# A change to a kernel

A Trainium2 kernel in Tile. Each change is traced through the code before it is run; then its result is given, and at the end why.

## The inputs

From the reference program:

~~~python
D_MODEL = 1024
BATCH = 1
SEQ = 256
DEPTH = 2
GRID_W = 64
CTX_LEN = 256
EPS = 1e-6
N_DIR = 2
D_CONV = D_MODEL // 4
D_MLSTM = D_MODEL // 2
D_LRU = D_MODEL // 4
D_MIX = D_CONV + D_MLSTM + D_LRU
CONV_WIDTH = 31
MLSTM_HEADS = 4
MLSTM_HD = D_MLSTM // MLSTM_HEADS
MLSTM_CHUNK = 128
LRU_HEADS = 4
LRU_BW = D_LRU // LRU_HEADS
LRU_CONV_WIDTH = 4
LRU_C = 8.0
SPLITS = (D_CONV, D_CONV, D_MLSTM, D_MLSTM, D_MLSTM, D_MLSTM,
          N_DIR * MLSTM_HEADS, N_DIR * MLSTM_HEADS, D_LRU, D_LRU)
IN_COLS = sum(SPLITS)
N_GROUPS = 4
EXPERTS_PER_GROUP = 4
N_EXPERTS = N_GROUPS * EXPERTS_PER_GROUP
TOP_K = 2
D_EXPERT = 512
kernel_name = 'hybrid_conv_mlstm_rglru_hmoe_dit'
~~~

The reference program's inputs, by name, type and shape:

~~~text
x: float32 [1, 256, 1024]
c: float32 [1, 1024]
ctx: float32 [1, 256, 1024]
c_ctx: float32 [1024]
w_mod: float32 [2, 1024, 6144]
b_mod: float32 [2, 6144]
norm1_g: float32 [2, 1024]
norm2_g: float32 [2, 1024]
w_in: float32 [2, 1024, 3088]
conv_w: float32 [2, 31, 256]
conv_b: float32 [2, 256]
conv_ln_g: float32 [2, 256]
conv_ln_b: float32 [2, 256]
mlstm_b_i: float32 [2, 2, 4]
mlstm_b_f: float32 [2, 2, 4]
mlstm_norm_g: float32 [2, 512]
lru_conv_w: float32 [2, 2, 4, 256]
lru_conv_b: float32 [2, 2, 256]
lru_w_a: float32 [2, 2, 4, 64, 64]
lru_b_a: float32 [2, 2, 256]
lru_w_x: float32 [2, 2, 4, 64, 64]
lru_b_x: float32 [2, 2, 256]
lru_lambda: float32 [2, 2, 256]
w_out: float32 [2, 1024, 1024]
w_rg: float32 [2, 1024, 4]
b_rg: float32 [2, 4]
w_re: float32 [2, 1024, 16]
b_re: float32 [2, 16]
w_gate: float32 [2, 16, 1024, 512]
w_up: float32 [2, 16, 1024, 512]
w_down: float32 [2, 16, 512, 1024]
final_g: float32 [1024]
~~~

## The kernel

This version passes the check below. Parts that the changes do not touch are left out, as marked.

~~~python
from contextlib import ExitStack
import concourse.bass as bass
import concourse.tile as tile
from concourse import mybir
from concourse._compat import with_exitstack
F32 = mybir.dt.float32
F32R = mybir.dt.float32r
I32 = mybir.dt.int32
AF = mybir.ActivationFunctionType
OP = mybir.AluOpType
AX = mybir.AxisListType
P = 128
D = 1024
KC = 8
NE = 16
EPS = 1e-6
BIG = 1e30
DH = 128
NTAP = 31
C_IDENT, C_MB0, C_MB1, C_TRI0, C_TRI1, C_STRICT, C_IOTA = [128 * i for i in range(7)]
C_MISC = 128 * 7
NCONST = C_MISC + 32
RING = 7
OVER = 3
NPE = 1
BP = (2, 3)
ENGS = [mybir.EngineType.PE, mybir.EngineType.Activation, mybir.EngineType.DVE]
RING2 = (2, 4)
START = {mybir.EngineType.Activation, mybir.EngineType.DVE, mybir.EngineType.Pool, mybir.EngineType.SP}
LOE = ((0, 1), (0, 1), (0, 1), (0, 1))
ORDER = [4 * g + j for j in range(4) for g in (0, 2, 1, 3)]
@with_exitstack
def hybrid_kernel(ctx, tc, x, c, cx, c_ctx, w_mod, b_mod, norm1_g, norm2_g, w_in, conv_w, conv_b, conv_ln_g,
# ... lines 34 to 37 left out
    V, S, G, T = nc.vector, nc.scalar, nc.gpsimd, nc.tensor
    keep = ctx.enter_context(tc.tile_pool(name="keep", bufs=1))
    ring = ctx.enter_context(tc.tile_pool(name="ring", bufs=RING))
    dram = ctx.enter_context(tc.tile_pool(name="dram", bufs=1, space=bass.MemoryType.DRAM))
    box = {}
    def show(name, ap):
        if dbg is not None and name in dbg:
            nc.sync.dma_start(dbg[name], ap)
    Yd = dram.tile([NE - NPE, P, D], F32, name="Yd", tag="Yd")
    cnt = [0]
    def bank(shape=(P, 512)):
        cnt[0] += 1
        return box["ps"].tile(list(shape), F32, tag="ps", name=f"ps{cnt[0]}", bufs=box["nps"])
    def kt(shape, dt=F32, name=None, tag=None, bufs=1):
        return keep.tile(list(shape), dt, name=name, tag=tag or name, bufs=bufs)
# ... lines 53 to 64 left out
    def halves(a):
        return a[0].rearrange("(i p) d -> p i d", p=P)
    def hload(a, name, tag, pool=None):
        t = (pool or keep).tile([P, 2, D], F32, name=name, tag=tag, bufs=1)
        nc.sync.dma_start(t, halves(a))
        return t
    def pair(tag, name, dt=F32):
        return [kt([P, 4, 512], dt, name=f"{name}{h}", tag=f"{tag}{h}") for h in "ab"]
# ... lines 73 to 75 left out
    def rows(a, s, **kw):
        return a.rearrange(s, **kw)
# ... lines 78 to 91 left out
    def load_rows(gi, eng):
        rt = box["rows"][:, gi]
        o = 0
        for name, ap in groups[gi]:
            n = ap.shape[0]
            eng.dma_start(rt[o:o + n, :], ap)
            col[name] = (gi, o, n)
            o += n
        rts.append((rt, o))
    def columns(gi):
        rt, o = rts[gi]
        pc = kt([P, o], name=f"pc{gi}")
        ps = bank()
        T.transpose(ps[:, :o], rt[:o, :], ident[:o, :o])
        V.tensor_copy(pc, ps[:, :o])
        for name, _ in groups[gi]:
            _, o0, n = col[name]
            col[name] = pc[:, o0:o0 + n]
    cS = kt([P, KC, 32], name="cS")
    V.memset(cS, 0.0)
    cwh = kt([P, 2 * NTAP * 2], name="cwh")
# ... lines 113 to 115 left out
    def first_columns():
        columns(0)
        S.activation(cS[:, :, 0], col["c"], AF.Silu)
        S.activation(cS[:, :, 1], col["cc"], AF.Silu)
    def other_columns():
        for gi in (2, 3):
            columns(gi)
        V.tensor_scalar(cwh, col["cw"], 0.5, None, op0=OP.mult)
        for name, t in halfs.items():
            V.tensor_scalar(t, col[name], 0.5, None, op0=OP.mult)
        lam = col["lam"]
        lsp = kt([P, 8], name="lsp")
        lt = kt([P, 8], name="lt")
        V.tensor_scalar(lt, lam, -1.0, 0.0, op0=OP.mult, op1=OP.max)
        V.scalar_tensor_tensor(lsp, lam, -1.0, lam, op0=OP.mult, op1=OP.min)
        S.activation(lsp, lsp, AF.Exp)
        S.activation(lsp, lsp, AF.Ln, bias=onec)
        V.tensor_tensor(lsp, lsp, lt, op=OP.add)
        V.tensor_scalar(scol, lsp, -4.0, None, op0=OP.mult)
        V.tensor_scalar(snh, lsp, 2.0, None, op0=OP.mult)
    bif, brt = [], []
    def load_biases():
        for l in range(2):
            t = kt([P, 16], name=f"bif{l}")
            nc.gpsimd.dma_start(t[:, 0:8], mlstm_b_i[l].rearrange("d h -> (d h)").partition_broadcast(P))
            nc.gpsimd.dma_start(t[:, 8:16], mlstm_b_f[l].rearrange("d h -> (d h)").partition_broadcast(P))
            bif.append(t)
            t = kt([P, 20], name=f"brt{l}")
            nc.gpsimd.dma_start(t[:, 0:4], b_rg[l].partition_broadcast(P))
            nc.gpsimd.dma_start(t[:, 4:20], b_re[l].partition_broadcast(P))
            brt.append(t)
    modc = [kt([P, 48, 2], name=f"modc{l}") for l in range(2)]
    s1 = [kt([P, KC, 2], name=f"s1_{l}") for l in range(2)]
    s2 = [kt([P, KC, 2], name=f"s2_{l}") for l in range(2)]
    wn = [0]
    def wtile(src, shape, pool=None):
        wn[0] += 1
        t = (pool or ring).tile(list(shape), F32, tag="w", name=f"w{wn[0]}")
        nc.sync.dma_start(t, src)
        return t
    def split(eng, hi, lo, raw):
        S.copy(hi, raw)
        eng.tensor_tensor(lo, raw, hi.bitcast(F32), op=OP.subtract)
    def wpair(w, a, lo=None):
        raw = wcols(w, a)
        wn[0] += 1
        return raw, *[(lo if p == "l" and lo is not None else None) or
                      ring.tile([P, KC, 256], F32R, tag="w", name=f"w{wn[0]}{p}") for p in "hl"]
    def whalf(raw, hi, lo, hf):
        sl = slice(4 * hf, 4 * hf + 4)
        split((V, G)[hf], hi[:, sl], lo[:, sl], raw[:, sl])
    def wsplit(w, a):
        r = wpair(w, a)
        for hf in range(2):
            whalf(*r, hf)
        return r[1:]
    def wcols(w, a, n=256):
        return wtile(w[:, a:a + n].rearrange("(k p) f -> p k f", p=P), [P, KC, n])
    def mod_ld(l, q):
        return [wcols(w_mod[l], q * 512 + hf * 256) for hf in range(2)]
    def mod_mm(l, q, tmp, ws=None):
        ps = bank()
        for hf in range(2):
            w = ws[hf] if ws else wcols(w_mod[l], q * 512 + hf * 256)
            for k in range(KC):
                j = k % 4
                T.matmul(ps[32 * j:32 * j + 32, hf * 256:hf * 256 + 256], cS[:, k, :], w[:, k, :],
                         start=(k < 4), stop=(k >= 4))
        mp = tmp.tile([P, 512], F32, tag="t2", name=f"mp{l}_{q}")
        S.copy(mp, ps)
        return mp
    def mod_fin(l, q, mp):
        ps2 = bank([P, 4, P])
        for f in range(4):
            T.transpose(ps2[:, f, :], mp[:, f * P:f * P + P], ident)
        mc = modc[l][:, 4 * q:4 * q + 4, :]
        V.tensor_reduce(mc, ps2.rearrange("p f (j m) -> p f m j", m=32)[:, :, 0:2, :], axis=AX.X, op=OP.add)
        b = col[f"bm{l}"][:, 4 * q:4 * q + 4]
        V.tensor_tensor(mc, mc, b.unsqueeze(2).to_broadcast([P, 4, 2]), op=OP.add)
    def mod_pair(l, q, tmp):
        mod_fin(l, q, mod_mm(l, q, tmp))
    def mod_scale(dst, l, ch, g, a=0, b=KC):
        for m in range(2):
            V.scalar_tensor_tensor(dst[l][:, a:b, m], modc[l][:, 8 * ch + a:8 * ch + b, m], 1.0,
                                   col[g][:, 8 * l + a:8 * l + b], op0=OP.add, op1=OP.mult)
    def gate_rows(l, ch, pool, tag, ms, bufs=1):
        g = {}
        for m in ms:
            t = pool.tile([P, D], F32, tag=tag, name=f"gr{l}_{ch}_{m}", bufs=bufs)
            for hf in range(2):
                ps = bank()
                for f in range(4):
                    k = 8 * ch + 4 * hf + f
                    T.transpose(ps[:, f * P:f * P + P], modc[l][:, k, m:m + 1].to_broadcast([P, P]), ident)
                S.copy(t[:, hf * 512:hf * 512 + 512], ps)
            g[m] = t
        return g
    def rstd_of(h, ss, junk, sq=None):
        if sq is None:
            for i in range(2):
                S.activation(junk[i], h[:, i, :], AF.Square, accum_out=ss[:, 0, i:i + 1])
        else:
            V.tensor_reduce(ss[:, 0, :], sq, axis=AX.X, op=OP.add)
        V.tensor_scalar(ss[:, 1, :], ss[:, 0, :], 1.0 / D, EPS, op0=OP.mult, op1=OP.add)
        G.tensor_tensor(ss[:, 2, :], ss[:, 1, :], mhalf[:, 0:2], op=OP.pow)
        return ss[:, 2]
    def norm_nat(h, xs, r):
        for i in range(2):
            V.tensor_scalar(xs[i], h[i], r[:, i:i + 1], None, op0=OP.mult)
        return xs
    def norm_t(xs, kp):
        ps = bank([P, 2, 2, P])
        for kk in range(2):
            k = 2 * kp + kk
            for i in range(2):
                T.transpose(ps[:, kk, i, :], xs[i][:, k * P:k * P + P], ident)
        return ps
    def norm_ev(ps, kp, m, l, sc, ch, dst, lo, c0, perm, tmp, tag="t2", eng=None, both=None):
        k2 = slice(2 * (kp % 2), 2 * (kp % 2) + 2)
        d = dst[kp // 2][:, k2, c0:c0 + 256]
        if lo is not None:
            cnt[0] += 1
            raw = tmp.tile([P, 2, 256], F32, tag, f"un{cnt[0]}")
# ... lines 239 to 241 left out
        def put(eng, t, kk):
            k = 2 * kp + kk
            o = t[:, kk].rearrange("p (w r) -> p r w", r=4) if perm else t[:, kk]
            if eng is S:
                S.activation(o, srcs[kk], AF.Identity, bias=modc[l][:, 8 * ch + k, m:m + 1],
                             scale=sc[l][:, k, m:m + 1])
            else:
                V.tensor_scalar(o, srcs[kk], sc[l][:, k, m:m + 1], modc[l][:, 8 * ch + k, m:m + 1],
                                op0=OP.mult, op1=OP.add)
# ... lines 251 to 257 left out
        else:
            both.append(([lambda kk=kk: put((S, V)[m], d, kk) for kk in range(2)],
                         [lambda kk=kk: put((V, S)[m], raw, kk) for kk in range(2)],
                         lambda: (eng or V).tensor_tensor(lo[kp // 2][:, k2, c0:c0 + 256], raw, d.bitcast(F32),
                                                          op=OP.subtract)))
            return
        if lo is not None:
            (eng or V).tensor_tensor(lo[kp // 2][:, k2, c0:c0 + 256], raw, d.bitcast(F32), op=OP.subtract)
    def norm_T(xs, m, l, sc, ch, dst, lo, c0, perm, tmp):
        for kp in range(4):
            norm_ev(norm_t(xs, kp), kp, m, l, sc, ch, dst, lo, c0, perm, tmp, eng=(V, G)[LOE[kp][m]])
    def thin0(ps, w, srcs, n, ks, last=True, first=True):
        for si, src in enumerate(srcs):
            for k in ks:
                j = k % 4
                T.matmul(ps[32 * j:32 * j + 32, :n], w[:, k, :], src[k // 4][:, k % 4, :n],
                         start=(first and si == 0 and k < 4), stop=(last and si == len(srcs) - 1 and k >= 4))
    def thin1(w, srcs, nt, tmp, name, ps=None):
        n = nt * P
        if ps is None:
            ps = bank()
            thin0(ps, w, srcs, n, range(KC))
        sb = tmp.tile([P, 512], F32, tag="t2", name=f"{name}s")
        S.copy(sb[:, :n], ps[:, :n])
        return sb
    def thin2(sb, nt):
        ps2 = bank([P, 4, P])
        for i in range(nt):
            T.transpose(ps2[:, i, :], sb[:, i * P:i * P + P], ident)
        return ps2.rearrange("p i (j m) -> p i m j", m=32)[:, 0:nt]
    def mixer(l, hs, fill):
        last = l == 1
        nseq = 1 if last else 2
        NO = 256 * nseq
        nto = 2 * nseq
        with tc.tile_pool(name=f"mx{l}", bufs=1, reuse_waits="tile") as mx, \
                tc.tile_pool(name=f"mp{l}", bufs=1, space=bass.MemoryType.PSUM, reuse_waits="tile") as mps:
            box["ps"], box["nps"] = mps, 8
            NB = {"t2": 4, "t4": 4, "q4": 6, "sm": 4}
            class tmp:
                @staticmethod
                def tile(shape, dt, tag, name, bufs=None):
                    return mx.tile(list(shape), dt, tag=tag, name=name, bufs=bufs or NB[tag])
            def t4(name, shape):
                return tmp.tile(shape, F32, "t4", f"{name}{l}")
            def q4(name, shape):
                return tmp.tile(shape, F32, "q4", f"{name}{l}")
            def t2(name, shape=(P, 512)):
                return tmp.tile(shape, F32, "t2", f"{name}{l}")
            def sm(name, shape, dt=F32, tag=None):
                return mx.tile(list(shape), dt, name=f"{name}{l}", tag=tag or name)
            def pump(n=1):
                for _ in range(n):
                    late = box.pop("late", None)
                    if fill:
                        box["late"] = fill.pop(0)(tmp)
                    if late:
                        late()
            ngh = sm("ngh", [P, 512])
            def ld_ngh():
                nc.sync.dma_start(ngh, mlstm_norm_g[l].partition_broadcast(P))
            def half_ngh():
                V.tensor_scalar(ngh, ngh, 0.5, None, op0=OP.mult)
            def thin_w():
                w = sm("w16", [P, KC, 32])
                V.memset(w, 0.0)
                nc.sync.dma_start(w[:, :, 0:16], w_in[l, :, 2560:2576].rearrange("(k p) e -> p k e", p=P))
                return w
            if l == 0:
# ... lines 327 to 331 left out
                for gi in (2, 3):
                    load_rows(gi, nc.gpsimd)
                load_biases()
                warm = sm("warm", [P, 1])
                S.activation(warm, onec, AF.Silu)
                mw = {0: mod_ld(0, 0)}
                xin = [hload(x, "xl", "hl"), hload(cx, "xc", "B", mx)]
                mw[2] = mod_ld(0, 2)
                w16 = thin_w()
                wx = wpair(w_in[l], 2576, sm("wxl", [P, KC, 256], F32R, tag="C"))
                for q in (1, 3):
                    mw[q] = mod_ld(0, q)
                wg = wpair(w_in[l], 256)
                nc.sync.dma_start(blob[:, P:], consts[:, P:])
                ld_ngh()
                first_columns()
                uh = pair("uT", f"uh{l}", F32R)
                ul = pair("uL", f"ul{l}", F32R)
                xs, pss = [], {}
                def into(m):
                    h = xin[m]
                    x2 = [t4(f"xs{m}{i}", [P, D]) for i in range(2)]
                    xs.append(norm_nat([h[:, i, :] for i in range(2)], x2, rstd_of(h, sm(f"ss{m}", [P, 3, 2]), x2)))
                def turn(kps):
                    for m in range(2):
                        for kp in kps:
                            pss[kp, m] = norm_t(xs[m], kp)
                def ev(kps):
                    both = []
                    for kp in kps:
                        for m in range(2):
                            norm_ev(pss[kp, m], kp, m, l, s1, 0, uh, ul, 256 * m, False, tmp, "q4", (V, G)[m], both)
                    for hi, _, _ in both:
                        for f in hi:
                            f()
                    for _, un, _ in both:
                        for f in un:
                            f()
                    for _, _, lo in both:
                        lo()
                def warm_up(n):
                    for _ in range(n):
                        T.matmul(wps[:, 0:P], ident, ident, start=True, stop=True)
# ... lines 375 to 377 left out
                wps = bank()
                warm_up(7)
                into(0)
                into(1)
                turn((0, 1))
                mp2 = mod_mm(0, 2, tmp, mw[2])
                warm_up(3)
                w0 = [wx[1:]]
                sl = slice(0, 4)
                V.tensor_copy(wx[1][:, sl], wx[0][:, sl])
                G.tensor_tensor(wx[2][:, sl], wx[0][:, sl], wx[1][:, sl].bitcast(F32), op=OP.subtract)
                mod_fin(0, 2, mp2)
                warm_up(6)
                mod_scale(s1, 0, 1, "n1", 0, 4)
                ev((0, 1))
                whalf(*wx, 1)
            else:
                uh, ul = box["u"]
                w16 = thin_w()
                w0 = box["w0"]
                ld_ngh()
                half_ngh()
            def U(u, k):
                return u[k // 4][:, k % 4, :]
            def zT(w, c0, n, ps=None, ks=range(KC), js=range(3)):
                if ps is None:
                    ps = bank()
                hi, lo = w
                for j in js:
                    a, b = ((hi, uh), (lo, uh), (hi, ul))[j]
                    for k in ks:
                        T.matmul(ps[:, :n], a[:, k, c0:c0 + P], U(b, k)[:, :n], start=(j == 0 and k == 0),
                                 stop=(j == 2 and k == KC - 1))
                return ps
            def znat(ws, i):
                ps = bank()
                for hp, (hi, lo) in enumerate(ws):
                    j = 0
                    for a, b in ((hi, uh), (lo, uh), (hi, ul)):
                        for k in range(KC):
                            T.matmul(ps[:, 256 * hp:256 * hp + 256], U(b, k)[:, i * P:i * P + P], a[:, k, :],
                                     start=(j == 0), stop=(j == 3 * KC - 1))
                            j += 1
                return ps
            u32 = [[t.bitcast(F32) for t in u] for u in (uh, ul)]
            gps, zps = None, [None] * 2
            if l == 0:
                zps = [bank() for _ in range(2)]
                gps = wps
                def z_part(ks, js):
                    for ch in range(2):
                        zT(w0[0], ch * P, 512, zps[ch], ks, js)
                lo4, hi4 = range(4), range(4, KC)
                z_part(lo4, (0, 1))
                mp1 = mod_mm(0, 1, tmp, mw[1])
                turn((2, 3))
                mod_fin(0, 1, mp1)
                other_columns()
                thin0(gps, w16, u32[:1], 512, lo4, False)
                mp3 = mod_mm(0, 3, tmp, mw[3])
                warm_up(0)
                mod_fin(0, 3, mp3)
                z_part(lo4, (2,))
                thin0(gps, w16, u32[1:], 512, lo4, False, False)
                mod_scale(s1, 0, 1, "n1", 4, KC)
                ev((2, 3))
                z_part(hi4, (0, 1))
                thin0(gps, w16, u32[:1], 512, hi4, False, False)
                for hf in range(2):
                    whalf(*wg, hf)
                half_ngh()
                z_part(hi4, (2,))
                thin0(gps, w16, u32[1:], 512, hi4, True, False)
                mn.__exit__(None, None, None)
            bd = sm("bd", [P, 2, 2, 2, P])
            V.memset(bd, 0.0)
            for wi, w in enumerate((lru_w_a, lru_w_x)):
                for e in range(2):
                    for d in range(2):
                        nc.sync.dma_start(bd[64 * e:64 * e + 64, wi, d, :, 64 * e:64 * e + 64],
                                          w[l, d].rearrange("(q e) i o -> e i q o", e=2)[e])
            AB = sm("AB", [P, 4, 64])
            Bn = sm("Bn", [P, 4, 8])
# ... lines 461 to 465 left out
            LT = sm("LT", [64, 4])
# ... lines 467 to 474 left out
            def gates1():
                gt["s"] = thin1(w16, u32, 4, tmp, f"g{l}", gps)
            def gates2():
                pg = thin2(gt["s"], 4)
                V.tensor_reduce(ig, pg[:, :, 0:16, :], axis=AX.X, op=OP.add)
                V.tensor_tensor(ig, ig, bif[l][:, None, :].to_broadcast([P, 4, 16]), op=OP.add)
                V.tensor_scalar(fm, ig[:, :, 8:16], 0.0, None, op0=OP.min)
                V.scalar_tensor_tensor(fe, ig[:, :, 8:16], -1.0, ig[:, :, 8:16], op0=OP.mult, op1=OP.min)
                S.activation(fe, fe, AF.Exp)
                S.activation(fe, fe, AF.Ln, bias=onec)
                for d in range(2):
                    V.tensor_tensor(Lf[:, :, 32 * d:32 * d + 4], fm[:, :, 4 * d:4 * d + 4],
                                    fe[:, :, 4 * d:4 * d + 4], op=OP.subtract)
# ... lines 488 to 501 left out
            def gates4():
                AT = t2("AT", (64, 4, P))
# ... lines 504 to 507 left out
                MT = t2("MT", (64, 4, P))
# ... lines 509 to 520 left out
            def gates5():
                pmn = bank([P, 4, 64])
                for i in range(4):
                    T.transpose(pmn[:, i, :], gt["MT"][:, i, :], ident[:64, :64])
                for d in range(2):
                    V.tensor_copy(Mn[:, :, 4 * d:4 * d + 4], pmn[:, :, 32 * d:32 * d + 4])
                V.tensor_tensor(emt, Mn, Bn, op=OP.add)
                S.activation(emt, emt, AF.Exp, scale=-1.0)
# ... lines 529 to 543 left out
            def lru_scan(ch):
# ... lines 545 to 556 left out
                V.scalar_tensor_tensor(th, th, 0.5, ti, op0=OP.mult, op1=OP.mult)
                lo, cxs = slice(0, 256), slice(256, 512)
                V.tensor_tensor_scan(xc[:, 0, cxs], aa[:, 0, cxs], th[:, 0, cxs], 0.0, op0=OP.mult, op1=OP.add)
                V.tensor_tensor_scan(xc[:, 0, lo], aa[:, 0, lo], th[:, 0, lo], xc[:, 0, 511:512],
                                     op0=OP.mult, op1=OP.add)
                V.tensor_tensor_scan(xc[:, 1, cxs][:, ::-1], aa[:, 1, cxs][:, ::-1], th[:, 1, cxs][:, ::-1], 0.0,
                                     op0=OP.mult, op1=OP.add)
                V.tensor_tensor_scan(xc[:, 1, lo][:, ::-1], aa[:, 1, lo][:, ::-1], th[:, 1, lo][:, ::-1],
                                     xc[:, 1, 256:257], op0=OP.mult, op1=OP.add)
                V.tensor_tensor(rh[:, ch, :], xc[:, 0, :NO], xc[:, 1, :NO], op=OP.add)
            cb = t4("cb", [P, 2, nseq, 286])
            G.memset(cb[:, :, :, 0:15], 0.0)
# ... lines 569 to 572 left out
            G.memset(xp[:, :, :, 259:262], 0.0)
            rh = t4("rh", [P, 2, NO])
            if last:
                qT = sm("qT", [P, 4, 256])
            else:
                qT = kt([P, 4, 512], name=f"qT{l}", tag="hl")
            kT = sm("kT", [P, 4, 512], tag="B")
            def z_x(wx):
                gates1()
                for ch in range(2):
                    ps = zps[ch] or zT(wx, ch * P, 512)
                    S.copy(xp[:, ch, :, 3:259], ps.rearrange("p (s t) -> p s t", s=2))
                    if last or ch == 0:
                        (gates2, gates3)[ch]()
                    lru_taps(ch)
            def z_conv(wv, wg, between):
                for ch in range(2):
                    pg = zT(wg, ch * P, NO)
                    tg = t2(f"tg{ch}")
                    S.activation(tg[:, :NO], pg[:, :NO], AF.Tanh, scale=0.5)
                    between[2 * ch]()
                    pv = zT(wv, ch * P, NO)
                    V.scalar_tensor_tensor(cb[:, ch, :, 15:271], tg[:, :NO].rearrange("p (s t) -> p s t", t=256), 1.0,
                                           pv[:, :NO].rearrange("p (s t) -> p s t", t=256), op0=OP.add, op1=OP.mult)
                    between[2 * ch + 1]()
            def z_qk(off, dst, n, scl, between):
                for hp in range(2):
                    w = wsplit(w_in[l], off + 256 * hp)
                    for hh in range(2):
                        ps = zT(w, hh * P, n)
                        S.activation(dst[:, 2 * hp + hh, :n], ps[:, :n], AF.Copy, scale=scl)
                        between[2 * hp + hh]()
                    pump()
            def none():
                pass
            chain = (gates4, lambda: lru_scan(0), gates5, lambda: lru_scan(1))
            if last:
                z_conv(w0[0], w0[1], (none,) * 4)
                z_x(wsplit(w_in[l], 2576))
                z_qk(512, qT, NO, DH ** -0.5, chain)
            else:
                z_x(w0[0])
                chain = (gates3, *chain)
                z_conv(wsplit(w_in[l], 0), wg[1:], chain[:4])
                z_qk(512, qT, NO, DH ** -0.5, (chain[4], none, none, none))
            z_qk(1024, kT, 512, 1.0, (none,) * 4)
            for ch in range(2):
                for j in range(NTAP):
                    wcol = cwh[:, (l * NTAP + j) * 2 + ch:(l * NTAP + j) * 2 + ch + 1]
                    src = cb[:, ch, :, j:j + 256]
                    if j == 0:
                        V.tensor_scalar(acc[:, ch], src, wcol, col["cb"][:, 2 * l + ch:2 * l + ch + 1],
                                        op0=OP.mult, op1=OP.add)
                    else:
                        V.scalar_tensor_tensor(acc[:, ch], src, wcol, acc[:, ch], op0=OP.mult, op1=OP.add)
            wr = kt([P, KC, 32], name=f"wr{l}", tag="wr")
            G.memset(wr, 0.0)
            nc.sync.dma_start(wr[:, :, 0:4], w_rg[l].rearrange("(k p) e -> p k e", p=P))
# ... lines 631 to 633 left out
            def st_tile(i):
                pS = bank([P, 4, P])
                for hd in range(4):
                    T.matmul(pS[:, hd, :], kT[:, hd, i * P:i * P + P], qT[:, hd, i * P:i * P + P],
                             start=True, stop=True)
                STs[i] = tmp.tile([P, 4, P], F32, "st", f"st{l}_{i}", 2)
                S.copy(STs[i], pS)
# ... lines 641 to 647 left out
            def chunk_a(n):
                X2_, kw2, qs2 = (q4(f"{s}{n}", [P, 2, 4, P]) if ok else None
                                 for s, ok in (("X", not last or n >= 2), ("kw", n < 3),
                                               ("qs", n > 0 and (not last or n >= 2))))
                for d in range(2):
                    i = orders[d][n]
                    outp = (i < 2) or not last
                    pM = bank([P, 4, P])
                    for hd in range(4):
                        T.transpose(pM[:, hd, :], Mn[:, i, 4 * d + hd:4 * d + hd + 1].to_broadcast([P, P]), ident)
                    e = P - 1 if d == 0 else 0
                    nx = tmp.tile([P, 16], F32, "nx", f"nx{l}_{n}_{d}", 6)
# ... lines 660 to 676 left out
                    if outp:
                        X = X2_[:, d]
# ... lines 679 to 690 left out
            def chunk_b(n):
                for d in range(2):
                    i, outp, nx, kw, X, qs = ch_[n, d]
                    Cd = Cs[d]
                    if outp:
                        dn = tmp.tile([P, 8], F32, "dn", f"dn{l}_{n}_{d}", 4)
# ... lines 697 to 719 left out
                    if outp:
# ... lines 721 to 723 left out
                        for hd in range(4):
                            src = nums[hd // 2][:, hd % 2, 0:P]
                            o = hacc[:, i, hd * P:hd * P + P]
                            if i not in seen:
                                S.activation(o, src, AF.Copy, scale=dn[:, hd:hd + 1])
                            else:
                                V.scalar_tensor_tensor(o, src, dn[:, hd:hd + 1], o, op0=OP.mult, op1=OP.add)
                        seen.add(i)
            if l == 0:
                z = q4("zero", [P, D])
                G.memset(z, 0.0)
                for n in range(NE - NPE):
                    nc.sync.dma_start(Yd[n, 64:P, :], z[64 * (n % 2):64 * (n % 2) + 64, :])
            wvs = [wsplit(w_in[l], 1536 + 256 * hp) for hp in range(2)]
            def v_tile(i):
                ps = znat(wvs, i)
                S.copy(va[:, i, :, 0:P], ps.rearrange("p (h e) -> p h e", h=4))
            sts = (0, 1) if last else (2, 3, 0, 1)
            if not last:
                st_tile(2)
                st_tile(3)
# ... lines 745 to 760 left out
            def ln_in():
                for i in range(nto):
                    ps = bank([P, 2, P])
                    for ch in range(2):
                        T.transpose(ps[:, ch, :], acc[:, ch].rearrange("p s t -> p (s t)")[:, i * P:i * P + P], ident)
                    flat = ps.rearrange("p c e -> p (c e)")
                    V.bn_stats(bst[:, i, :], flat)
                    V.bn_aggr(bag[:, i, 0:2], bst[:, i, :])
                    V.tensor_scalar(bag[:, i, 2:3], bag[:, i, 1:2], EPS, None, op0=OP.add)
                    G.tensor_tensor(bag[:, i, 3:4], bag[:, i, 2:3], mhalf[:, 0:1], op=OP.pow)
                    V.tensor_scalar(xnat[:, i, :], flat, bag[:, i, 0:1], bag[:, i, 3:4], op0=OP.subtract, op1=OP.mult)
            def unperm(t, *src):
                if last:
                    return (t.rearrange("p (r w) -> p w r", r=4),
                            *(a.rearrange("p (w r) -> p w r", r=4) for a in src))
                return (t, *src)
            def ln_out():
                for ch in range(2):
# ... lines 779 to 782 left out
                    y, th = t2(f"y{ch}"), t2(f"th{ch}")
                    S.activation(th[:, :NO], ps[:, :NO], AF.Tanh, scale=halfs["lg"][:, ci], bias=halfs["lb"][:, ci])
                    S.activation(y[:, :NO], ps[:, :NO], AF.Identity, scale=halfs["lg"][:, ci], bias=halfs["lb"][:, ci])
                    m = t2(f"mc{ch}")
                    o, a, b = unperm(m[:, :NO], th[:, :NO], y[:, :NO])
                    V.scalar_tensor_tensor(o, a, 1.0, b, op0=OP.add, op1=OP.mult)
                    split(V, mixOh[:, ch, :], mixOl[:, ch, :], m[:, :NO])
            wgl = wsplit(w_in[l], 2832)
            mixOh = sm("mixOh", [P, 4, NO], F32R, tag="B")
            mixOl = sm("mixOl", [P, 4, NO], F32R)
            def lru_gate(ch):
                ps = zT(wgl, ch * P, NO)
                g1, g2 = t2(f"g1{ch}"), t2(f"g2{ch}")
                S.copy(g1[:, :NO], ps[:, :NO])
                G.tensor_tensor(g2[:, :NO], g1[:, :NO], g1[:, :NO], op=OP.mult)
                G.tensor_tensor(g2[:, :NO], g2[:, :NO], g1[:, :NO], op=OP.mult)
                V.scalar_tensor_tensor(g2[:, :NO], g2[:, :NO], 0.044715, g1[:, :NO], op0=OP.mult, op1=OP.add)
                S.activation(g2[:, :NO], g2[:, :NO], AF.Tanh, scale=0.7978845608028654)
                V.scalar_tensor_tensor(g1[:, :NO], g2[:, :NO], 1.0, g1[:, :NO], op0=OP.add, op1=OP.mult)
                m = t2(f"ml{ch}")
                o, a, b = unperm(m[:, :NO], rh[:, ch, :], g1[:, :NO])
                V.scalar_tensor_tensor(o, a, 0.5, b, op0=OP.mult, op1=OP.mult)
                split(V, mixOh[:, 2 + ch, :], mixOl[:, 2 + ch, :], m[:, :NO])
            lru_gate(0)
            chunk_b(2)
            chunk_a(3)
            lru_gate(1)
            ln_in()
            wos = [wsplit(w_in[l], 2048 + 256 * hp) for hp in range(2)]
            ogs = {}
            def o_tile(i):
                ps = znat(wos, i)
                ogs[i] = og = t2(f"og{i}")
                S.activation(og, ps, AF.Tanh, scale=0.5)
                V.scalar_tensor_tensor(og, og, 1.0, ngh, op0=OP.add, op1=OP.mult)
            def fin_a(i):
                mst = tmp.tile([P, 4, 6], F32, "mst", f"mst{l}_{i}", 2)
                mag = tmp.tile([P, 4, 4], F32, "mag", f"mag{l}_{i}", 2)
# ... lines 821 to 830 left out
            def fin_b(i):
                ps = bank([P, 4, P])
                for hd in range(4):
                    T.transpose(ps[:, hd, :], hacc[:, i, hd * P:hd * P + P], ident)
                if last:
                    hi, lo = (m.rearrange("p h (r w) -> p h w r", r=4)[:, :, 32 * i:32 * i + 32, :]
                              for m in (mixM[0], mixM[1]))
                    src = ps.rearrange("p h (w r) -> p h w r", r=4)
                    for hd in range(4):
                        split(V, hi[:, hd], lo[:, hd], src[:, hd])
                else:
                    split(V, mixM[0][:, i], mixM[1][:, i], ps)
            chunk_b(3)
            mixM = [None, None]
            if last:
                mixM[0] = sm("mixMh", [P, 4, NO], F32R, tag="C")
                mixM[1] = sm("mixMl", [P, 4, NO], F32R)
            else:
                mixM[0] = sm("mixMh", [P, nto, 4, P], F32R, tag="C")
                mixM[1] = kt([P, nto, 4, P], F32R, name=f"mixMl{l}", tag="hl")
            ot = (0, 1) if last else (2, 3, 0, 1)
            for n, i in enumerate(ot):
# ... lines 853 to 866 left out
            def MX(p, k, i):
                if 2 <= k < 6:
                    return mixM[p][:, k - 2, i * P:i * P + P] if last else mixM[p][:, i, k - 2, :]
                return (mixOh, mixOl)[p][:, k % 4, i * P:i * P + P]
            def w_o(qd, ip):
                if qd not in wo:
# ... lines 873 to 902 left out
    def moe(l, hs, fill):
        last = l == 1
        NT = 2 if last else 4
        NTOK = NT * P
        with tc.tile_pool(name=f"mo{l}", bufs=1, reuse_waits="tile") as mo, \
                tc.tile_pool(name=f"op{l}", bufs=1, space=bass.MemoryType.PSUM, reuse_waits="tile") as ops:
            box["ps"], box["nps"] = ops, 4 if last else 6
            NB = {"t2": 3, "t4": 2, "gr": NT // 2, "sm": 4, "t8": 2, "Y": 2 if last else 3, "Yp": 2}
            yp = "Yp" if last else "t4"
            pec = range(0 if last else NE - NPE, NE)
            def mt(name, shape, dt=F32, tag=None, bufs=1):
                return mo.tile(list(shape), dt, name=f"{name}{l}", tag=tag or name, bufs=bufs)
            class tmp:
                @staticmethod
                def tile(shape, dt, tag, name, bufs=None):
                    return mo.tile(list(shape), dt, tag=tag, name=name, bufs=bufs or NB[tag])
# ... lines 919 to 922 left out
            def ewt(src, shape):
                wn[0] += 1
                ne[0] += 1
                kind = slots[ne[0] % len(slots)]
                if kind == "r":
                    t = ring.tile(list(shape), F32, tag="w", name=f"w{wn[0]}")
                elif kind == "m":
                    t = mo.tile(list(shape), F32, tag="w2", name=f"w{wn[0]}", bufs=RING2[l])
                else:
                    t = kt(shape, name=f"w{wn[0]}", tag=kind)
                nc.sync.dma_start(t, src)
                return t
            def pump(n=1):
                for _ in range(n):
                    late = box.pop("late", None)
                    if fill:
                        box["late"] = fill.pop(0)(tmp)
                    if late:
                        late()
            if not last:
                vh = mt("vh", [P, NT, D], F32R)
            def flush():
                if "late" in box:
                    box.pop("late")()
# ... lines 947 to 960 left out
            def bc(t, n=4):
                return t.unsqueeze(2).to_broadcast([P, NT, n])
            m4 = [mt(f"m4_{j}", [P, NT, 4]) for j in range(6)]
            m1 = [mt(f"m1_{j}", [P, NT]) for j in range(8)]
            def first_max(src, oh, mx_):
                V.tensor_reduce(mx_, src, axis=AX.X, op=OP.max)
                V.tensor_tensor(oh, src, bc(mx_), op=OP.is_ge)
                V.tensor_tensor(oh, oh, d4, op=OP.mult)
                V.tensor_reduce(m1[7], oh, axis=AX.X, op=OP.max)
                V.tensor_tensor(oh, oh, bc(m1[7]), op=OP.is_equal)
# ... lines 971 to 983 left out
            def spread(A, oh):
                V.tensor_tensor(A, ohg.unsqueeze(3).to_broadcast([P, NT, 4, 4]),
                                oh[:, :, None, :].to_broadcast([P, NT, 4, 4]), op=OP.mult)
            V.tensor_tensor(el, oh1, oh2, op=OP.add)
            spread(AA, el)
            AA = AA.rearrange("p i g j -> p i (g j)")
# ... lines 990 to 994 left out
            def onehot(pr):
                P2 = tmp.tile([P, NT, 256], F32R, "t4", f"P2_{l}_{pr}")
                for j in range(2):
                    e = ORDER[2 * pr + j]
                    for i in range(NT):
                        V.tensor_scalar(P2[:, i, j * P:j * P + P], iota1, pm1[:, i, e:e + 1], None, op0=OP.is_equal)
                XT = tmp.tile([P, KC, 256], F32, "t8", f"XT{l}_{pr}")
                st[pr] = XT, P2
# ... lines 1003 to 1093 left out
            X2 = ops.tile([P, 512], F32, name=f"X2_{l}", tag="X2")
            Y2 = ops.tile([P, 512], F32, name=f"Y2_{l}", tag="Y2")
# ... lines 1096 to 1098 left out
            if last:
                X1 = ops.tile([P, 512], F32, name="X1", tag="X1")
                Z.append(ops.tile([P, 512], F32, name="Y3", tag="Y3"))
# ... lines 1102 to 1104 left out
            def ahead(done, less=0):
                while len(wt) < min(6 * NE, 6 * done + len(slots) - less):
                    x, j = divmod(len(wt), 6)
                    e = ORDER[x]
                    if j < 4:
                        w, hf = (w_gate, w_up)[j % 2], j // 2
                        src = w[l, e, 512 * hf:512 * hf + 512, :].rearrange("(k p) f -> p k f", p=P)
                        wt.append(ewt(src, [P, 4, 512]))
                    else:
                        hf = j - 4
                        src = w_down[l, e, 256 * hf:256 * hf + 256, :].rearrange("(k p) f -> p k f", p=P)
                        wt.append(ewt(src, [P, 2, D]))
            def load_w(x):
                g0, u0, g1, u1, d0, d1 = wt[6 * x:6 * x + 6]
                return [g0, g1, u0, u1, d0, d1]
            def gu(x, b, ps, ws):
                XT = st[x // 2][0]
                w, q = (64, 512) if b is None else (32, 256)
                c0 = (x % 2) * P + 32 * (b or 0)
                o0 = 256 * ((b or 0) % 2)
                for k in range(KC):
                    for t in range(P // w):
                        g, f0 = (t, 0) if b is None else (t // 2, 256 * (t % 2))
                        T.matmul(ps[w * t:w * t + w, o0:o0 + q], XT[:, k, c0:c0 + w],
                                 ws[2 * g + k // 4][:, k % 4, f0:f0 + q], start=(k == 0), stop=(k == KC - 1))
            def evac(x, b, ps):
                gs = tmp.tile([P, 512], F32, "t2", f"gs{l}_{x}_{b}")
                if x in pec:
                    V.tensor_tensor(gs.rearrange("p (b f) -> p b f", b=2), ps.rearrange("p (b f) -> p b f", b=2),
                                    Wc[:, x, 2 * b:2 * b + 2].unsqueeze(2).to_broadcast([P, 2, 256]), op=OP.mult)
                else:
                    S.copy(gs, ps)
                return gs
            def act(x, b, gs):
# ... lines 1139 to 1141 left out
                sg = tmp.tile([P, 4, 64], F32, "sg", f"sg{l}_{x}_{b}", 2)
                hT = tmp.tile([P, 4, 64], F32, "hT", f"hT{l}_{x}_{b}", 3)
# ... lines 1144 to 1153 left out
            def down(b, hT, ps, ws):
                w, q = (64, 512) if b == 0 else (32, 256)
                o0 = 256 if b == 2 else 0
                for k in range(4):
                    if b == 0:
                        hk = hT[:, k, :]
                    else:
                        hk = hT[:, 2 * (b - 1) + k % 2, 32 * (k // 2):32 * (k // 2) + 32]
                    for t in range(P // w):
                        T.matmul(ps[w * t:w * t + w, o0:o0 + q], hk, ws[4 + k // 2][:, k % 2, q * t:q * t + q],
                                 start=(k == 0), stop=(k == 3))
            pt_ = {}
            pend = []
            def prep(x):
# ... lines 1168 to 1179 left out
                if last:
                    PT = tmp.tile([P, 2, NT * P], F32R, "PT", f"PT{l}_{x}", 2)
                else:
                    if x == pec[0]:
                        box["PT"] = tmp.tile([P, 2, 2, NT * P], F32R, "t8", f"PT{l}")
                    PT = box["PT"][:, x - pec[0]]
# ... lines 1186 to 1189 left out
            def down_w(b, hT, ws):
                for k in range(4):
                    for h in range(2):
                        r0 = 64 * (h ^ b)
                        T.matmul(Z[h][r0:r0 + 64, :], hT[:, k, :], ws[4 + k // 2][:, k % 2, 512 * h:512 * h + 512],
                                 start=(k == 0), stop=(k == 3))
            def spread_y(x, ms):
                ys = {}
                for m in ms:
                    whole = x == NE - 1
                    if whole:
                        t2 = tmp.tile([P, 2, 512], F32, yp, f"yt{l}_{x}_{m}")
                    for h in range(2):
# ... lines 1203 to 1206 left out
                        t = tmp.tile([P, 512], F32, "Y", f"yt{l}_{x}_{m}{h}")
                        y2 = tmp.tile([P, 2, 512], F32R, yp, f"y2{l}_{x}_{m}{h}")
# ... lines 1209 to 1212 left out
            def totals():
                return [yas[i][:, 0] if yas and i < taken[0] else hs[i // 2][:, i % 2] for i in range(NT)]
            def to_tokens(x, ys, src, dst=None):
                dst = dst or src
                ts = [2 * m + ii for m in range(NT // 2) if (m, 0) in ys for ii in range(2)]
                for i in ts:
                    for h in range(2):
                        ps = bank()
                        pt = pt_[x][:, h, i * P:i * P + P]
                        for j, y in enumerate(ys[i // 2, h]):
                            T.matmul(ps, pt if len(ys[i // 2, h]) == 2 else pt.bitcast(F32), y, start=(j == 0),
                                     stop=(j == len(ys[i // 2, h]) - 1))
                        sl = slice(512 * h, 512 * h + 512)
                        V.tensor_tensor(dst[i][:, sl], src[i][:, sl], ps, op=OP.add)
            def store(x, b, ps, n_s):
                Y = tmp.tile([P, 512], F32, "Y", f"Y{l}_{x}_{b}")
                if b == 0:
                    S.copy(Y, ps)
                    nc.scalar.dma_start(Yd[x, 0:64, :].rearrange("s (h f) -> h s f", f=512), Y)
                else:
                    V.tensor_copy(Y, ps)
                    for c in range(2):
                        s0 = 64 + 32 * c
                        nc.scalar.dma_start(Yd[x, s0:s0 + 32, :].rearrange("s (h f) -> h s f", f=256),
                                            Y[:, 256 * c:256 * c + 256], cond=(n_s > s0))
            def overflow():
                n_any = nc.values_load(cnti[0:1, NE:NE + 1], min_val=0, max_val=NTOK)
                with tc.If(n_any > P):
                    cw = mt("cw", [P, NT, NE + 1])
                    cw2 = mt("cw2", [P, NT, NE])
                    fh = tmp.tile([P, 2, 512], F32, yp, f"fh{l}")
                    V.memset(cw, 0.0)
                    V.scalar_tensor_tensor(cw[:, :, 0:NE], pm1, float(P) + 0.5, Wt, op0=OP.is_gt, op1=OP.mult)
                    with tc.For_i(0, NE, 1) as ei:
                        def lw(w, k, c0):
                            wn[0] += 1
                            t = tmp.tile([P, 512], F32, "Y", f"w{wn[0]}")
                            nc.scalar.dma_start(t, w[l][bass.ds(ei, 1), k * P:k * P + P, c0:c0 + 512]
                                                .rearrange("o p f -> p (o f)"))
                            return t
                        for m in range(NT // 2):
                            for w in (w_gate, w_up):
                                pw = [bank(), bank()]
                                for k in range(KC):
                                    wk = lw(w, k, 0)
                                    vn = tmp.tile([P, 2, P], F32, "sg", f"vn{m}{k}", 2)
# ... lines 1259 to 1265 left out
                                    vk = tmp.tile([P, 2, P], F32, "hT", f"vk{m}{k}", 3)
# ... lines 1267 to 1275 left out
                            for i in range(2):
# ... lines 1277 to 1280 left out
                                ht = tmp.tile([P, 512], F32, "t2", f"ft{m}{i}")
                                V.tensor_copy(ht, pt)
                                hts.append(ht)
                            for hf in range(2):
# ... lines 1285 to 1290 left out
                                for i in range(2):
                                    hh = hs[m][:, i, sl]
                                    yt = tmp.tile([P, 512], F32, "t2", f"fy{m}{hf}{i}")
# ... lines 1294 to 1298 left out
            def fetch():
                Yf = Yd.rearrange("e s d -> (e s) d")
                for i in range(NT):
                    if i % 2 == 0:
                        ya = mt(f"ya{i}", [P, 2, 2, D], tag=("vh", "vl")[i // 2])
                    yas.append(ya[:, i % 2])
                    for cc in range(2):
                        G.indirect_dma_start(out=yas[i][:, cc, :], out_offset=None, in_=Yf,
                                             in_offset=bass.IndirectOffsetOnAxis(ap=rowi[:, cc, i:i + 1], axis=0),
                                             bounds_check=(NE - NPE) * P - 1, oob_is_err=False)
            def gate(ts):
                ps = bank()
                T.matmul(ps[:, 0:2 * NT], ident, wsel.rearrange("p c i -> p (c i)"), start=True, stop=True)
                ws2 = mt(f"ws2{ts[0]}", [P, 2, NT])
                V.tensor_copy(ws2, ps[:, 0:2 * NT].rearrange("p (c i) -> p c i", c=2))
                return ts, ws2
            def take(ts, ws2):
                taken[0] += len(ts)
                for i in ts:
                    h, y = hs[i // 2][:, i % 2, :], yas[i]
                    S.activation(y[:, 0, :], y[:, 0, :], AF.Copy, scale=ws2[:, 0, i:i + 1])
                    for hf in range(2):
                        sl = slice(512 * hf, 512 * hf + 512)
                        V.scalar_tensor_tensor(y[:, 0, sl], y[:, 1, sl], ws2[:, 1, i:i + 1], y[:, 0, sl],
                                               op0=OP.mult, op1=OP.add)
                        V.tensor_tensor(y[:, 0, sl], y[:, 0, sl], gr[i // 2][:, sl], op=OP.mult)
                        G.tensor_tensor(y[:, 0, sl], h[:, sl], y[:, 0, sl], op=OP.add)
            def count(x):
                e = ORDER[x]
                return T.value_load(cnti[0:1, e:e + 1], min_val=0, max_val=NTOK)
            n_next = count(0)
            ahead(0)
            for x in range(NE):
                e = ORDER[x]
                ws = load_w(x)
                if last and x == NE - 2:
                    fin = tmp.tile([P, 2, D], F32, "t8", "fin")
# ... lines 1336 to 1437 left out
            if last:
                ys = spread_y(NE - 1, (0,))
                xn = tmp.tile([P, 2, D], F32, "t8", "xn")
                ss = [tmp.tile([P, 4], F32, "sm", f"fs{i}") for i in range(2)]
# ... lines 1442 to 1459 left out
    def mod_late(l, q, tmp):
        mp = mod_mm(l, q, tmp)
        def fin():
            mod_fin(l, q, mp)
            if (l, q) == (1, 3):
                mod_scale(s1, 1, 1, "n1")
        return fin
# ... lines 1467 to 1472 left out
_INS = ['x', 'c', 'ctx', 'c_ctx', 'w_mod', 'b_mod', 'norm1_g', 'norm2_g', 'w_in', 'conv_w', 'conv_b', 'conv_ln_g',
# ... lines 1474 to 1476 left out
_OUTS = [((1, 256, 1024), 'float32')]
# ... lines 1478 to 1497 left out
def kernel(**inputs):
# ... lines 1499 to 1505 left out
    for name in _INS + ['consts']:
        a = _constants() if name == 'consts' else _np.ascontiguousarray(inputs[name])
        arrays[f"in_{name}_dram"] = a
        args.append(nc.dram_tensor(f"in_{name}_dram", a.shape, _mybir.dt.from_np(a.dtype), kind="ExternalInput").ap())
    for i, (shape, dtype) in enumerate(_OUTS):
        dt = _mybir.dt.from_np(_np.dtype(dtype))
        args.append(nc.dram_tensor(f"out_{i}_dram", shape, dt, kind="ExternalOutput").ap())
# ... lines 1513 to 1518 left out
~~~

## The check

Each version is built for the chip and then run in the instruction-level simulator with its race detector on. The run must end, and the outputs must be finite and agree with the reference within bounds. A version can fail by a data race, a semaphore race, a deadlock, NaN or inf, wrong values, a read of memory that it has not written, or a refusal by the build. The simulator fills memory that was never written with NaN and refuses most reads of bytes that still belong to an earlier tile. Tile gives a tile its slot at its first write; tiles of one tag take their slots in the order in which the code first writes them, while other ready work may be reordered; a deadlock over slots is found when the kernel is built.

## Change 1, to the kernel above

~~~diff
--- before.py
+++ after.py
@@ -156,8 +156,8 @@
     def split(eng, hi, lo, raw):
         S.copy(hi, raw)
         eng.tensor_tensor(lo, raw, hi.bitcast(F32), op=OP.subtract)
-    def wpair(w, a, lo=None):
-        raw = wcols(w, a)
+    def wpair(w, a, lo=None, raw=None):
+        raw = raw or wcols(w, a)
         wn[0] += 1
         return raw, *[(lo if p == "l" and lo is not None else None) or
                       ring.tile([P, KC, 256], F32R, tag="w", name=f"w{wn[0]}{p}") for p in "hl"]
@@ -342,6 +342,7 @@
                 for q in (1, 3):
                     mw[q] = mod_ld(0, q)
                 wg = wpair(w_in[l], 256)
+                wv = wcols(w_in[l], 0)
                 nc.sync.dma_start(blob[:, P:], consts[:, P:])
                 ld_ngh()
                 first_columns()
@@ -387,7 +388,7 @@
                 V.tensor_copy(wx[1][:, sl], wx[0][:, sl])
                 G.tensor_tensor(wx[2][:, sl], wx[0][:, sl], wx[1][:, sl].bitcast(F32), op=OP.subtract)
                 mod_fin(0, 2, mp2)
-                warm_up(6)
+                warm_up(12)
                 mod_scale(s1, 0, 1, "n1", 0, 4)
                 ev((0, 1))
                 whalf(*wx, 1)
@@ -425,22 +426,23 @@
                 zps = [bank() for _ in range(2)]
                 gps = wps
                 def z_part(ks, js):
-                    for ch in range(2):
-                        zT(w0[0], ch * P, 512, zps[ch], ks, js)
+                    for j in js:
+                        for ch in range(2):
+                            zT(w0[0], ch * P, 512, zps[ch], ks, (j,))
                 lo4, hi4 = range(4), range(4, KC)
                 z_part(lo4, (0, 1))
                 mp1 = mod_mm(0, 1, tmp, mw[1])
                 turn((2, 3))
                 mod_fin(0, 1, mp1)
-                other_columns()
-                thin0(gps, w16, u32[:1], 512, lo4, False)
                 mp3 = mod_mm(0, 3, tmp, mw[3])
                 warm_up(0)
+                thin0(gps, w16, u32[:1], 512, lo4, False)
                 mod_fin(0, 3, mp3)
                 z_part(lo4, (2,))
-                thin0(gps, w16, u32[1:], 512, lo4, False, False)
                 mod_scale(s1, 0, 1, "n1", 4, KC)
                 ev((2, 3))
+                other_columns()
+                thin0(gps, w16, u32[1:], 512, lo4, False, False)
                 z_part(hi4, (0, 1))
                 thin0(gps, w16, u32[:1], 512, hi4, False, False)
                 for hf in range(2):
@@ -448,6 +450,9 @@
                 half_ngh()
                 z_part(hi4, (2,))
                 thin0(gps, w16, u32[1:], 512, hi4, True, False)
+                wv = wpair(w_in[l], 0, raw=wv)
+                for hf in range(2):
+                    whalf(*wv, hf)
                 mn.__exit__(None, None, None)
             bd = sm("bd", [P, 2, 2, 2, P])
             V.memset(bd, 0.0)
@@ -613,7 +618,7 @@
             else:
                 z_x(w0[0])
                 chain = (gates3, *chain)
-                z_conv(wsplit(w_in[l], 0), wg[1:], chain[:4])
+                z_conv(wv[1:], wg[1:], chain[:4])
                 z_qk(512, qT, NO, DH ** -0.5, (chain[4], none, none, none))
             z_qk(1024, kT, 512, 1.0, (none,) * 4)
             for ch in range(2):
~~~

### Trace

1. The hunks, in the diff's order.
 - `wpair` gains `raw=None`; `raw = raw or wcols(w, a)` allocates a raw tile (pool `ring`, tag "w") only if none is given.
 - `wv = wcols(w_in[l], 0)` is added after `wg = wpair(w_in[l], 256)`: one more "w" tile, [P, 8, 256] F32, written at once by a sync DMA.
 - `warm_up(6)` becomes `warm_up(12)`: bank `wps`, columns 0 to 127.
 - `z_part` loops `j` outside `ch`: banks `zps[0]`, `zps[1]`.
 - `other_columns()` and the two `thin0(..., lo4, ...)` calls move: `gps` (= `wps`), `col`, `scol`, `snh`, `cwh`.
 - `wpair(w_in[l], 0, raw=wv)` plus two `whalf` calls come after the last `thin0`: two "w" tiles for hi and lo.
 - `z_conv` takes `wv[1:]` in place of `wsplit(w_in[l], 0)`.

2. `raw or wcols(...)`: for `wx` and `wg` raw is None, so the path is the former one. For `wv` the tile is an object of the same kind as `lo`, which already stands on the left of an `or` in this function. Then `wv` is (raw, hi, lo), `whalf(*wv, hf)` matches `whalf(raw, hi, lo, hf)`, and `wv[1:]` is (hi, lo), which `zT` unpacks. Closed. In layer 1 the name `wv` is unbound, but the line that uses it is in the `else` of `if last`; closed.

3. Slots of tag "w". `ring` has `bufs=RING`, 7 slots. A tile takes its slot at its first write, in code order. First writes in layer 0, from the printed lines:
 - 1, 2: `mw[0]` (two `wcols` DMAs).
 - 3, 4: `mw[2]`.
 - 5: `wx` raw. Its hi is a ring tile but nothing writes it yet; its lo is the `sm` tile of tag "C", outside the ring.
 - 6, 7: `mw[1]`. 8, 9: `mw[3]`.
 - 10: `wg` raw; hi and lo unwritten so far.
 - 11, new: `wv` raw.
 - 12: `wx` hi, at `V.tensor_copy(wx[1][:, sl], wx[0][:, sl])`.
 - then `wg` hi and lo, then `wv` hi and lo.
 Lines 327 to 331 and 375 to 377 are left out; they may hold the use of `mw[0]`. The count takes `mw[0]` as released before `mw[2]`, the most favourable case.

4. The same count without the new tile: `wx` hi is the eleventh. Seven slots plus the releases of tiles 1 to 4 (`mw[0]`, and `mw[2]` by `mod_mm(0, 2, tmp, mw[2])`, which stands before the copy) give eleven. So the ring was exactly full at that point, with no spare.

5. With the new tile: 8 and 9 take the slots of `mw[0]`, 10 and 11 the two of `mw[2]`. After `mod_mm(0, 2, ...)` the seven holders are `wx` raw, `mw[1]` twice, `mw[3]` twice, `wg` raw and `wv` raw. `wx` hi, the twelfth, needs a fifth release. Which holder can go?
 - `wx` raw: its last reader is `whalf(*wx, 1)`, which writes more of `wx` hi and comes after the blocked copy. No.
 - `wg` raw: read by `whalf(*wg, hf)`, whose `S.copy(hi, raw)` makes the first write of `wg` hi, tile 13, behind tile 12 in the same tag. No.
 - `wv` raw: read by the new `whalf(*wv, hf)`, again behind tile 12. No.
 - `mw[1]`: read by `mod_mm(0, 1, tmp, mw[1])`.
 - `mw[3]`: read by `mod_mm(0, 3, tmp, mw[3])`.

6. Can `mod_mm(0, 1)` run before `wx` hi is written? In code it comes after `z_part(lo4, (0, 1))`, whose matmuls read `a[:, k, c0:c0 + P]` with `a` = `wx` hi (j = 0) and `wx` lo (j = 1). Its own operands are `cS` and `mw[1]`, so the data would allow it to be pulled forward on TensorE. Its output, however, is `ps = bank()`, a tile of tag "ps". The first writes of that tag before it, in code order, include `zps[0]` and `zps[1]`, first written by the j = 0 matmuls of `z_part(lo4, (0, 1))`. Tiles of one tag are first written in code order, so the bank of `mod_mm(0, 1)` cannot be taken until both `zps` tiles have been written.

7. The cycle: `wx` hi waits for a ring slot; the earliest release is that of `mw[1]`, by `mod_mm(0, 1)`; its bank follows the first write of `zps[0]`; that matmul reads `wx` hi. `mod_mm(0, 3)` comes later still in "ps". No other printed line releases a "w" tile in between.

8. Does the new `j`-outer loop loosen this? For j = 0 both channels still read `hi`; for j = 1 they read `lo`, but the j = 0 matmul with k = 0 is the first write of each bank. Nothing precedes the read of `wx` hi. The cycle stays.

9. Could the DMA of `wv` raw slip behind the copy into `wx` hi, since it is needed late? It stands before that copy in the code and both are first writes of tag "w", so the tag's order fixes it ahead. The DMA itself is not stuck: it waits for `mw[2]`, and then holds the slot that `wx` hi had.

10. The remaining places. `warm_up(12)` repeats start=True matmuls into `wps`; they precede the first `thin0`, whose start=True (first, si = 0, k < 4) comes for each 32-partition quadrant j once, and the Trainium skill says such a matmul clears the written bits of its bank in the quadrants it writes. Fine.
 The `j`-outer order keeps one start per `zps` bank (j = 0, k = 0) and one stop at j = 2, k = 7; the two banks are distinct. Fine.

11. `other_columns()` moves after `ev((2, 3))`. Its outputs from groups 2 and 3 feed `cwh`, `halfs`, `scol`, `snh`. The moved-over lines read `col["bm0"]` in `mod_fin` and `col["n1"]` in `mod_scale`; both names were already read by `mod_fin(0, 2, mp2)` and `mod_scale(s1, 0, 1, "n1", 0, 4)`, ahead of the old place of `other_columns()`. Nothing lost. For banks, after `ev((2, 3))` the four `turn((2, 3))` banks can be released, so the move takes pressure off tag "ps".

12. Weighing: the operands, bank starts and moved reads close. The slot count does not: eleven places were exactly used and a twelfth tile is written ahead of `wx` hi, while the next release depends, through the bank order, on `wx` hi. This holds on every schedule that keeps each tag's order, and is met while slots are given out, before any value is computed. The forecast is a deadlock over slots, found when the kernel is built.

Verdict before the run: it deadlocks (chance of passing: 6 in 100).

### Result

The version deadlocked.

~~~text
DeadlockException: Deadlock detected!
Tile wr1_8671 (needed by I-8672, InstMemset from kernel.py::634) is waiting for a slot of tag 'wr' of pool 'keep' (bufs=1); all of that tag's slots are held by wr0_1213.
Tile cb0_540 (needed by I-541, InstMemset from kernel.py::573) is waiting for a slot of tag 't4' of pool 'mx0' (bufs=4); all of that tag's slots are held by xs000_209, xs010_210, xs100_218, xs110_219.
Tile w6h_144 (needed by I-269, InstTensorCopy from kernel.py::388) is waiting for a slot of tag 'w' of pool 'ring' (bufs=7); all of that tag's slots are held by w10_151, w11_153, w13_157, w5_142, w7_145, w8_147, w9_149.
If the tiles on a line above must be live at the same time, raise bufs= for their tag or give some of them another tag.
  line 1518, in kernel: with _tile.TileContext(nc) as tc:
~~~

## Trying a fix

Steps 5 to 7 found it: w6h is `wx` hi; w5, w7 to w11 and w13 fill the 7 slots, w13 being the early `wv` raw. The cb0 and wr1 lines follow. Repair: `wv` must take its slot after w6h, still ahead of `z_part`.

~~~diff
--- before.py
+++ after.py
@@ -343,5 +343,4 @@
                     mw[q] = mod_ld(0, q)
                 wg = wpair(w_in[l], 256)
-                wv = wcols(w_in[l], 0)
                 nc.sync.dma_start(blob[:, P:], consts[:, P:])
                 ld_ngh()
@@ -388,4 +387,5 @@
                 V.tensor_copy(wx[1][:, sl], wx[0][:, sl])
                 G.tensor_tensor(wx[2][:, sl], wx[0][:, sl], wx[1][:, sl].bitcast(F32), op=OP.subtract)
+                wv = wcols(w_in[l], 0)
                 mod_fin(0, 2, mp2)
                 warm_up(12)
~~~

`wx` hi is eleventh again and fits 7 slots plus the four releases of `mw[0]` and `mw[2]`. `wv` raw, `wg` hi, `wg` lo and `wv` hi then use the four places of `mw[1]` and `mw[3]`; `wv` lo uses that of `wx` raw, all released by earlier lines. The bank count stays at 8. The remaining risk is a left-out line that ties the buffer of `box["rows"]` to the later `other_columns()`. Chance of passing: 87 in 100.

The patched version passed the check.

The run confirms the slot cause; the patched version was not run on a chip. The patch cures the fault and gives up only some prefetch: `wv` now waits for a later release. Two words are too strong: "must take its slot after w6h" (`wx` hi outside the ring would also break the cycle), and "all released by earlier lines": `mod_mm(0, 1, ...)` and `whalf(*wx, 1)` come after the `wv` load. Nor does anything fix which tile gets which of the five places: `whalf(*wx, 1)` comes before `mod_mm(0, 1, ...)`, so `wv` raw may take that of `wx` raw. No run tested the moved `other_columns()` alone.

## Why change 1 failed

The deciding rule, first writes of a tag in code order, comes from the check's text. It makes a load that is needed late hold a place ahead of a tile that is needed sooner. Before the change nothing stood between `wg` raw and `wx` hi in tag "w", so `wx` hi took the last free place and `z_part` could run. That the bank order closes the cycle is likely, as the message prints no "ps" line.

On a chip. The build stops while the instructions are being ordered, so no program exists and nothing reaches a chip.

The trace in hindsight. Steps 5 to 7 decided it. Step 12's "a twelfth tile is written ahead of `wx` hi" is false: the tile ahead, `wv` raw, is the eleventh and `wx` hi itself the twelfth, as steps 3 and 5 have it. Step 7's "No other printed line releases a "w" tile in between" is too wide: `whalf(*wx, 1)` stands in between and releases `wx` raw, but it too waits for `wx` hi, as step 5 has it, so the cycle stays. Step 3 guessed that `mw[0]` is released, on left-out lines; w1 to w4 are absent from the holders, so that doubt is settled. Step 6's bank-order link is not named by the message and remains likely. Step 10's bank starts were never reached in the failing version, and step 11's moved reads were traced there but never run; the patched version keeps those lines and passed, though no run tested either alone.

To carry over. When a load is prefetched earlier into a ring, list the holders at each later first write in that tag and check that one can be released without the tile being waited for, counting the first-write order of other tags, such as that of the PSUM banks, among the dependencies.
